# A change to a kernel

A Trainium2 kernel in Tile. Each change is traced through the code before it is run; then its result is given, and at the end why.

## The inputs

From the reference program:

~~~python
D_MODEL = 1024
BATCH = 1
SEQ = 1024
DEPTH = 2
GRID_W = 64
CTX_LEN = 256
HEAD_DIM = 64
A_HEADS = 4
A_VDIM = 2 * HEAD_DIM
A_WIDTH = A_HEADS * A_VDIM
B_HEADS = 8
B_KV_HEADS = 2
B_REP = B_HEADS // B_KV_HEADS
B_WIDTH = B_HEADS * HEAD_DIM
A_Q_COLS = A_HEADS * 2 * HEAD_DIM
A_K_COLS = A_HEADS * 2 * HEAD_DIM
A_V_COLS = A_WIDTH
B_Q_COLS = B_HEADS * HEAD_DIM
B_K_COLS = B_KV_HEADS * HEAD_DIM
B_V_COLS = B_KV_HEADS * HEAD_DIM
IN_COLS = A_Q_COLS + A_K_COLS + A_V_COLS + B_Q_COLS + B_K_COLS + B_V_COLS
IN_SPLITS = (A_Q_COLS,
             A_Q_COLS + A_K_COLS,
             A_Q_COLS + A_K_COLS + A_V_COLS,
             A_Q_COLS + A_K_COLS + A_V_COLS + B_Q_COLS,
             A_Q_COLS + A_K_COLS + A_V_COLS + B_Q_COLS + B_K_COLS)
MIX_WIDTH = A_WIDTH + B_WIDTH
CONV_WIDTH = 3
MLP_HIDDEN = 4 * D_MODEL
ROPE_THETA = 10000.0
ROPE_FREQS = HEAD_DIM // 4
Q_BLOCK = 128
N_EVEN = (DEPTH + 1) // 2
N_ODD = DEPTH // 2
N_MOD = 6
EPS = 1e-6
def setup_inputs(seed: int = 0) -> dict:
    key = jax.random.key(seed)
    ks = jax.random.split(key, 20)
    f32 = jnp.float32
    nrm = lambda k, shp: jax.random.normal(k, shp, f32)
    d = D_MODEL
    return {
        "x": nrm(ks[0], (BATCH, SEQ, d)),
        "c": nrm(ks[1], (BATCH, d)),
        "ctx": nrm(ks[2], (BATCH, CTX_LEN, d)),
        "c_ctx": nrm(ks[3], (d,)),
        "ada_w": nrm(ks[4], (DEPTH, d, N_MOD * d)) * (0.5 * d ** -0.5),
        "ada_b": nrm(ks[5], (DEPTH, N_MOD * d)) * 0.02,
        "attn_w_in": nrm(ks[6], (N_EVEN, d, IN_COLS)) * d ** -0.5,
        "attn_w_out": nrm(ks[7], (N_EVEN, MIX_WIDTH, d)) * (MIX_WIDTH ** -0.5 * DEEPNORM_BETA),
        "diff_lambda": nrm(ks[8], (N_EVEN, 4, HEAD_DIM)) * 0.1,
        "diff_subln_g": 1.0 + 0.02 * nrm(ks[9], (N_EVEN, A_VDIM)),
        "q_norm_g": 1.0 + 0.02 * nrm(ks[10], (N_EVEN, HEAD_DIM)),
        "k_norm_g": 1.0 + 0.02 * nrm(ks[11], (N_EVEN, HEAD_DIM)),
        "conv_w_in": nrm(ks[12], (N_ODD, d, 3 * d)) * d ** -0.5,
        "conv_w": nrm(ks[13], (N_ODD, CONV_WIDTH, d)) * CONV_WIDTH ** -0.5,
        "conv_b": nrm(ks[14], (N_ODD, d)) * 0.02,
        "conv_w_out": nrm(ks[15], (N_ODD, d, d)) * (d ** -0.5 * DEEPNORM_BETA),
        "mlp_w1": nrm(ks[16], (DEPTH, d, MLP_HIDDEN)) * d ** -0.5,
        "mlp_w2": nrm(ks[17], (DEPTH, MLP_HIDDEN, d)) * (MLP_HIDDEN ** -0.5 * DEEPNORM_BETA),
        "ln_g": 1.0 + 0.02 * nrm(ks[18], (DEPTH, 2, d)),
        "ln_b": 0.02 * nrm(ks[19], (DEPTH, 2, d)),
    }
def setup_inputs(seed=0):
    import zlib
    import numpy as np
    out = dict(_drawn_inputs(seed))
    spreads = {}
    factors = {'ctx': 6.614,
     'c_ctx': 3.755,
     'ada_b': 2.836,
     'diff_lambda': 8.0,
     'diff_subln_g': 46.993,
     'q_norm_g': 8.0,
     'k_norm_g': 22.656,
     'conv_b': 24.162}
    for name, (base, spread) in spreads.items():
        noise = np.random.default_rng([zlib.crc32(name.encode()), seed]).standard_normal(out[name].shape)
        drawn = base * np.exp(spread * noise) if base else spread * noise
        out[name] = __import__('jax').numpy.asarray(drawn.astype(out[name].dtype))
    for name, factor in factors.items():
        out[name] = (out[name] * factor).astype(out[name].dtype)
    return out
~~~

## The kernel

This version passes the check below. Parts that the changes do not touch are left out, as marked.

~~~python
import concourse.bass as bass
import concourse.tile as tile
from concourse import mybir
F32 = mybir.dt.float32
F32R = mybir.dt.float32r
AF = mybir.ActivationFunctionType
ALU = mybir.AluOpType
AX = mybir.AxisListType
PSUM = bass.MemoryType.PSUM
P = 128
D = 1024
T = 1024
H2 = 512
NJ = D // P
NT = T // P
CTX = 256
NC = CTX // P
KT = NC + NT
KEYS = KT * P
HID = 4096
ALPHA = 4.0 ** 0.25
EPS = 1e-6
LAM_INIT = 0.8 - 0.6
GROUPS = ((0, 4), (4, 4), (8, 2))
# ... lines 25 to 38 left out
class Trunk:
    def __init__(self, tc, aps):
        self.tc = tc
        self.nc = tc.nc
        self.__dict__.update(aps)
    def pool(self, name, bufs=1, side=None, space=None):
        kw = dict(name=name, bufs=bufs, reuse_waits="tile")
        if side:
            kw["side"] = side
        if space is not None:
            kw["space"] = space
        return self.tc.tile_pool(**kw)
# ... lines 51 to 55 left out
    def sub(self, eng, out, a, hi):
        return eng.tensor_tensor(out=out, in0=a, in1=hi.bitcast(F32), op=ALU.subtract)
    def rsqrt(self, y, a, v_in, eps):
        nc = self.nc
        nc.scalar.activation(y, v_in, AF.Ln, bias=eps)
        nc.scalar.activation(y, y, AF.Exp, scale=-0.5)
# ... lines 62 to 65 left out
    def build(self):
        nc = self.nc
        nc.scalar.preload_act_table_set("natural_log_exp_and_others")
        with self.pool("const") as cp:
            self.cp = cp
            self.constants()
            with self.pool("one", space=PSUM) as op, self.pool("dram", space=bass.MemoryType.DRAM) as dp:
                self.op, self.dp = op, dp
                self.main()
    def main(self):
        qop = self.pool("qo", bufs=9, side="right")
        self.qo = qop.__enter__()
# ... lines 78 to 82 left out
        self.kvp.__exit__(None, None, None)
        self.small(None)
        with self.pool("gemm") as gp, self.pool("psg", space=PSUM) as pp:
            self.gp, self.pp = gp, pp
# ... lines 87 to 92 left out
            self.mlp(1, (3, None))
            self.hpg.__exit__(None, None, None)
            self.small(None)
    def small(self, name):
        if getattr(self, "upg", None):
            self.upg.__exit__(None, None, None)
            self.upg = None
# ... lines 100 to 106 stand in the diff
        return self.big.tile([P, D], dt, name=name, tag="big", bufs=10)
    def bt_rows(self, name):
        return [x for _ in range(NC + NT >> 1) for t in [self.bt(name)] for x in (t[:, 0:512], t[:, 512:1024])]
    def one(self):
        return self.op.tile([P, 512], F32, name="one", tag="one", bufs=2)
    def constants(self):
        nc, cp = self.nc, self.cp
        self.cols_t = cols = cp.tile([P, N_COLS], F32, name="cols")
        nc.sync.dma_start(out=cols, in_=self.cols)
        self.ident = cp.tile([P, P], F32, name="ident")
        nc.sync.dma_start(out=self.ident, in_=self.ident_d)
# ... lines 118 to 122 left out
        nc.scalar.activation(self.act, cols[:, 0:16], AF.Exp, scale=-1.0)
        nc.vector.tensor_scalar(out=self.act, in0=self.act, scalar1=1.0, scalar2=None, op0=ALU.add)
        nc.vector.reciprocal(out=self.act, in_=self.act)
        nc.vector.tensor_tensor(out=self.act, in0=self.act, in1=cols[:, 0:16], op=ALU.mult)
# ... lines 127 to 131 left out
        self.sdiv = cp.tile([P, P], F32, name="sdiv")
        nc.vector.memset(self.sdiv, 1.0 / P)
        self.sepsm = cp.tile([P, P], F32, name="sepsm")
# ... lines 135 to 137 left out
        self.nlam = cp.tile([P, 1], F32, name="nlam")
# ... lines 139 to 148 left out
        self.subg = cp.tile([P, 1], F32, name="subg")
# ... lines 150 to 153 left out
    def rows(self, bc, v, eng="V"):
        nc = self.nc
        for hh in range(2):
            pt = self.one()
# ... lines 158 to 166 left out
    def ada_dot(self, raw, bc, out, junk):
        self.nc.vector.scalar_tensor_tensor(out=junk, in0=raw, scalar=1.0, in1=bc, op0=ALU.mult, op1=ALU.mult,
                                            accum_out=out)
    def project(self):
        nc = self.nc
        cols = self.cols_t
        p1 = self.pool("p1")
        pl = p1.__enter__()
        pps = self.pool("ps1", space=PSUM)
        pp = pps.__enter__()
        def ps():
            return pp.tile([P, 512], F32, name="ps", tag="ps", bufs=6)
# ... lines 179 to 181 left out
        def wpiece(k, c0, n, lo_eng):
            raw = pl.tile([P, 512], F32, name="wraw", tag="wraw", bufs=2)
# ... lines 184 to 199 left out
        cc = self.cp.tile([P, NJ, 32], F32, name="condc")
# ... lines 201 to 204 left out
        wv, xs, raws = [], [], {}
# ... lines 206 to 250 left out
        ch = [self.qo.tile([P, 4, CTX], F32R, name=f"ch{j}", tag="qo") for j in range(2)]
        cl = [self.qo.tile([P, 4, CTX], F32R, name=f"cl{j}", tag="qo") for j in range(2)]
# ... lines 253 to 259 left out
        self.vA = self.bt_rows("vA")
# ... lines 261 to 264 left out
        self.kA = self.bt_rows("kA")
        self.kB = kv.tile([P, KT, P], F32, name="kB")
# ... lines 267 to 308 left out
        def headnorm(z, heads, zn):
            n = heads * 64
            sq = zn
# ... lines 312 to 325 left out
        def ada_some(n):
            for _ in range(n):
                if ada_left:
                    i = ada_left.pop(0)
                    raw = self.qo.tile([P, D], F32, name="adar", tag="qo")
# ... lines 331 to 338 left out
        tiles = list(range(NC, KT)) + list(range(NC))
# ... lines 340 to 347 left out
        def rest_b(t, z):
# ... lines 349 to 351 left out
            dst = self.kB[:, t, :] if t < NC else zn
            nc.vector.tensor_tensor(out=dst.rearrange("p (h d) -> p h d", h=2), in0=zn.rearrange("p (h d) -> p h d", h=2),
                                    in1=qkg[:, 1, :].unsqueeze(1).broadcast_to([P, 2, 64]), op=ALU.mult)
            if t >= NC:
                rope_to(zn, t - NC, 2, [(self.kB[:, t, :], 0, 128)], tmpk(), zn)
# ... lines 357 to 360 left out
        self.qA = [self.qo.tile([P, NT, P], F32, name=f"qA{h}", tag="qo") for h in range(4)]
        swept(list(range(NC, KT)), chunk(0, 512, nc.vector), 512, queries_a)
        swept(tiles, chunk(2048, 256, nc.vector), 256, rest_b)
        gain_table(0)
        self.qB = [self.qo.tile([P, NT, P], F32, name=f"qB{h}", tag="qo") for h in range(4)]
        wq = chunk(1536, 512, nc.gpsimd)
        for t, z in zip(range(2), groups([NC, NC + 1], wq, 512)):
            queries_b(t, z)
        self.at = Attention(self)
        for t in range(2, NT):
# ... lines 371 to 377 stand in the diff
        with self.pool("p2") as pl:
# ... lines 379 to 392 stand in the diff
        return self.gp.tile([P, H2], dt, name=name, tag="w", bufs=40)
    def ring(self, name, dt=F32):
        return self.gp.tile([P, T], dt, name=name, tag="a", bufs=6)
    def hl(self, name):
        t = self.ring(name, F32R)
        return t[:, 0:H2], t[:, H2:T]
    def hw(self, name):
        return self.wt(name, F32R), self.wt(name, F32R)
    def ht(self, name="H"):
        return [self.hp.tile([P, H2], F32R, name=name, tag="H", bufs=32) for _ in range(2)]
    def raw(self, name="raw"):
        return self.hp.tile([P, T], F32, name=name, tag="raw", bufs=5)
    def tmp(self):
        return self.ut("tmp")
    def weight(self, src, early=False, gate=None):
        nc = self.nc
        raw = self.bt("raw") if early else self.raw()
        nc.sync.dma_start(out=raw, in_=src)
        if gate is not None:
# ... lines 412 to 429 left out
    def centre(self, li, h):
# ... lines 431 to 433 left out
        mean = self.total(sums, H2)
        mb = self.ut("mb")
        self.nc.scalar.copy(out=mb, in_=mean)
        for j in range(NJ):
            a = self.acc[j, h]
            self.eng(NORM[li, h]["sub"][j]).tensor_tensor(out=a, in0=a, in1=mb, op=ALU.subtract)
    def split(self, src, lo_eng, to=None):
        hi, lo = to or (self.ut("hh", F32R), self.ut("hl", F32R))
        self.nc.scalar.copy(out=hi, in_=src)
        self.sub(lo_eng, lo, src, hi)
        return hi, lo
    def eng(self, c):
        return self.nc.gpsimd if c == "P" else self.nc.vector
    def gemm_out(self, w, hid, mod, gcol, norm=None, segs=HALVES, first=False, hook=None):
# ... lines 448 to 461 left out
        for o, n in segs:
            h, c = o // H2, slice(o % H2, o % H2 + n)
            sums = {}
            for j in range(NJ):
# ... lines 466 to 472 left out
                sq = self.ut("sq")[:, 0:n]
# ... lines 474 to 489 left out
        for s, (t, _) in enumerate(sums.values()):
            self.nc.tensor.matmul(ps, lhsT=self.odiv, rhs=t, start=s == 0, stop=s == len(sums) - 1)
        return ps
    def out_proj(self, bigp, qop):
# ... lines 494 to 497 left out
        for c in range(2):
            hid = {}
            for h in range(2):
                for k in range(4):
                    hid[k, h] = self.split(self.oT[c * 4 + k][:, h * H2:(h + 1) * H2], self.nc.vector,
                                           self.hl("hid") if h * 4 + k < 6 else None)
            if c == 1:
                bigp.__exit__(None, None, None)
                qop.__exit__(None, None, None)
                self.hpg = self.pool("hp", side="right")
                self.hp = self.hpg.__enter__()
            self.gemm_out(ws[c], hid, self.m0, 16, (0, (self.m0, 3)) if c == 1 else None, SEGMENTS[0] if c == 1 else HALVES,
                          hook=self.hook(0, c == 1))
    def hook(self, li, last):
        return {(2, 0): lambda: self.centre(li, 1)} if last else {(5, 1): lambda: self.centre(li, 0)}
    def acc_init(self):
        nc = self.nc
        for j in range(NJ):
            for h in range(2):
# ... lines 517 to 531 stand in the diff
        li, nxt = norm
        def L(key):
            return NORM[li, h][key]
        g = cols[:, C_LNG + li * 8:C_LNG + li * 8 + 8]
        b = cols[:, C_LNB + li * 8:C_LNB + li * 8 + 8]
        ag = self.aln[:, li * 8:li * 8 + 8]
        ab = self.aln[:, 32 + li * 8:32 + li * 8 + 8]
        if nxt is not None and h == 0 and c.start == 0:
            m, s0 = nxt
            gb = self.gb = self.cp.tile([P, 16], F32, name=f"gb{li}")
            sc = m[:, (s0 + 1) * 8:(s0 + 2) * 8]
            nc.vector.scalar_tensor_tensor(out=gb[:, 0:8], in0=sc, scalar=1.0, in1=g, op0=ALU.add, op1=ALU.mult)
            nc.vector.scalar_tensor_tensor(out=gb[:, 8:16], in0=sc, scalar=1.0, in1=b, op0=ALU.add, op1=ALU.mult)
            nc.vector.tensor_tensor(out=gb[:, 8:16], in0=gb[:, 8:16], in1=m[:, s0 * 8:s0 * 8 + 8], op=ALU.add)
        gb = getattr(self, "gb", None)
        var = self.total(sums, n)
        y, a = self.ut("y")[:, 0:n], self.ut("a")[:, 0:n]
        self.rsqrt(y, a, var, self.eps)
        for j in range(NJ):
            acc = self.acc[j, h][:, c]
            if nxt is None and L('hi')[j] == "D":
# ... lines 553 to 555 left out
                t0 = h * H2 + c.start
# ... lines 557 to 559 left out
            if nxt is None:
# ... lines 561 to 566 left out
                t0 = h * H2 + c.start
# ... lines 568 to 577 left out
            hi, lo = [t[:, c] for t in self.h[j, h]]
# ... lines 579 to 583 left out
                self.eng(L("hi")[j]).tensor_copy(out=hi, in_=x)
# ... lines 585 to 588 left out
        self.nc.scalar.activation(acc, acc, AF.Identity, bias=ab[:, j:j + 1], scale=ag[:, j:j + 1])
# ... lines 590 to 652 left out
    def combine(self, k):
        nc = self.nc
        gb = self.gb
        x = {}
        for kk in (k, k + 4):
            for h in range(2):
                x[kk - k, h] = self.tmp()
                nc.scalar.activation(x[kk - k, h], self.acc[kk, h], AF.Identity, bias=gb[:, 8 + kk:9 + kk], scale=gb[:, kk:kk + 1])
        t1 = self.tmp()
        nc.vector.tensor_tensor(out=t1, in0=x[0, 1], in1=x[0, 0], op=ALU.subtract)
        t3, t2, t4 = x[0, 1], x[4, 1], x[4, 0]
        nc.vector.tensor_tensor(out=t3, in0=x[4, 1], in1=x[0, 1], op=ALU.subtract)
        nc.vector.tensor_tensor(out=t2, in0=x[4, 1], in1=t1, op=ALU.subtract)
        nc.vector.tensor_tensor(out=t4, in0=x[4, 0], in1=t2, op=ALU.subtract)
        for i, (n, t) in enumerate(((2, t2), (3, t3), (1, t1), (4, t4))):
            if n == 3:
                hl = self.ht("T3")
            else:
                hl = self.hw(f"T{n}")
            self.split(t, self.eng('VPVP'[i]), hl)
            self.h[f"T{n}", k] = hl
    def quarters(self, srcs, done, between=None):
        nc = self.nc
        raws = []
        for src in srcs:
# ... lines 678 to 682 left out
        s1, s2 = s[:, 0:H2], s[:, H2:T]
# ... lines 684 to 694 left out
        ps3, p22 = both(raws[1])
# ... lines 696 to 710 left out
        nc.scalar.copy(out=c11, in_=x)
# ... lines 712 to 716 left out
        nc.scalar.copy(out=c12, in_=x)
        y = product(ps1, lambda k: h["T1", k])
        c22 = self.tmp()
        nc.scalar.copy(out=c22, in_=y)
# ... lines 721 to 733 left out
        q, parts, bparts, ps = {}, {}, {}, {}
        add, sub = ALU.add, ALU.subtract
        slots = [0]
# ... lines 737 to 768 left out
        def ahead(n):
            x, p = seq[n]
            if n == 0:
                for pp in pairs:
                    load("a11", pp)
                for pp in pairs:
                    load("a21", pp)
                    load("a22", pp)
            if x == 6:
                load("a12", p)
            if x == 4:
                load("a22", p, "a22r")
            if p % 2 == 0:
                make_b(x, p // 2)
            make_a(x, p)
# ... lines 784 to 831 left out
    def conv(self):
        nc = self.nc
        cols = self.cols_t
# ... lines 835 to 842 left out
        def convolve(j, u):
            y = [self.tmp() for _ in range(2)]
            w = [cols[:, C_CW + i * 8 + j:C_CW + i * 8 + j + 1] for i in range(3)]
            def add(o, i, c):
                nc.vector.scalar_tensor_tensor(out=o, in0=i, scalar=w[c], in1=o, op0=ALU.mult, op1=ALU.add)
# ... lines 848 to 856 left out
        def first(x, h):
            ps = self.gemm_in(ws[x], h * H2)
            if 8 <= x < 16:
                keep(x, h, ps)
            elif x >= 16:
                t = z[x - 8, h]
                nc.vector.tensor_tensor(out=t, in0=ps, in1=t, op=ALU.mult)
            elif (x, "y") in z:
                y = z[x, "y"][h]
                nc.vector.tensor_tensor(out=y, in0=ps, in1=y, op=ALU.mult)
                self.leave(y, x, h)
            else:
                keep(x, h, ps)
# ... lines 870 to 895 left out
        for j in range(2, NJ, 2):
            def values(i, h, c, src):
                kept(c, src)
                z[8 + j + i, h] = c
            def products(i, h, c, src):
                times(src, z[8 + j + i, h], c)
                z[16 + j + i, h] = c
            def gates(i, h, c, src):
                times(src, y[i][h], c)
                self.leave(c, j + i, h)
            self.quarters([self.cw_in[8 + j], self.cw_in[9 + j]], values)
            self.quarters([self.cw_in[16 + j], self.cw_in[17 + j]], products)
            y = [convolve(j + i, [z[16 + j + i, h] for h in range(2)]) for i in range(2)]
            self.quarters([self.cw_in[j], self.cw_in[j + 1]], gates)
        self.small("x")
        self.gq = []
        self.dense_out(self.cw_out, self.m1, 16, (2, (self.m1, 3)))
# ... lines 913 to 1082 stand in the diff
        self.at, self.t, self.nc, self.one = at, t, t.nc, t.one
        self.ones = at.pl.tile([P, 64], F32, name="ones")
        t.nc.gpsimd.memset(self.ones, 1.0)
        self.q, self.q2, self.k = {}, {}, {}
# ... lines 1087 to 1164 stand in the diff
            self.pv[j] = self.pp.tile([P, 512], F32, name="pv", tag="pv", bufs=1)
        pt = self.pt.pop((j, kt))
        for s in range(2):
            nc.tensor.matmul(self.pv[j][s * 64:(s + 1) * 64, :], lhsT=t.vB[:, kt, g * 64:(g + 1) * 64], rhs=pt[:, s, :],
                             start=kt == 0, stop=kt == KT - 1, tile_position=(0, s * 64))
    def finish(self, j):
# ... lines 1171 to 1222 stand in the diff
def _layout(x, c, ctx, c_ctx, ada_w, ada_b, attn_w_in, attn_w_out, diff_lambda, diff_subln_g, q_norm_g, k_norm_g,
            conv_w_in, conv_w, conv_b, conv_w_out, mlp_w1, mlp_w2, ln_g, ln_b):
    import numpy as np
    def a(v):
        return np.asarray(v)
    def cols(v):
        return a(v).reshape(-1, P).T
# ... lines 1230 to 1233 left out
    tok = np.arange(T)
    pos = np.stack([tok // 64, tok % 64], axis=-1).astype(f)
# ... lines 1236 to 1238 left out
    ct = np.stack([cos, cos], axis=2).reshape(T, 64)
    st = np.stack([-sin, sin], axis=2).reshape(T, 64)
    rope = np.stack([ct, st]).reshape(2, NT, P, 64).transpose(2, 0, 1, 3).reshape(P, 2 * NT * 64)
    packed = np.concatenate([cols(c), cols(c_ctx), cols(ada_b), cols(ln_g), cols(ln_b), cols(conv_w), cols(conv_b),
                             cols(diff_subln_g)], axis=1)
    arrays = dict(
        xT=a(x)[0].T, ctxT=a(ctx)[0].T, cols=packed, adaT=a(ada_w).transpose(0, 2, 1), w_in=a(attn_w_in)[0],
        w_out=a(attn_w_out)[0], lam=a(diff_lambda).reshape(1, 256),
# ... lines 1247 to 1252 left out
def kernel(**inputs):
# ... lines 1254 to 1258 left out
    aps = {n: nc.dram_tensor(f"in_{n}", v.shape, F32, kind="ExternalInput").ap() for n, v in arrays.items()}
    aps["out"] = nc.dram_tensor("out_0", (D, T), F32, kind="ExternalOutput").ap()
# ... lines 1261 to 1264 left out
~~~

## The check

Each version is built for the chip and then run in the instruction-level simulator with its race detector on. The run must end, and the outputs must be finite and agree with the reference within bounds. A version can fail by a data race, a semaphore race, a deadlock, NaN or inf, wrong values, a read of memory that it has not written, or a refusal by the build. The simulator fills memory that was never written with NaN and refuses most reads of bytes that still belong to an earlier tile. Tile gives a tile its slot at its first write; tiles of one tag take their slots in the order in which the code first writes them, while other ready work may be reordered; a deadlock over slots is found when the kernel is built.

## Change 1, to the kernel above

~~~diff
--- before.py
+++ after.py
@@ -100,7 +100,7 @@
         if name:
             self.upg = self.pool(name)
             self.up = self.upg.__enter__()
-            self.nu = dict(u=23, x=11, v=11)[name]
+            self.nu = dict(u=27, x=11, v=11)[name]
     def ut(self, name, dt=F32):
         return self.up.tile([P, 512], dt, name=name, tag="u", bufs=self.nu)
     def bt(self, name, dt=F32):
@@ -371,7 +371,9 @@
             z = groups([NC + t], wq, 512, [self.one()] if t == NT - 1 else None)[0]
             queries_b(t, z)
             if t == 3:
-                self.at.units[0].prepare()
+                for s, g in ((0, 0), (0, 1), (0, 2), (1, 0), (1, 1), (1, 2)):
+                    self.at.keys(0, s, g)
+                self.at.queries(0, 0)
         pps.__exit__(None, None, None)
         p1.__exit__(None, None, None)
     def attend(self):
@@ -379,14 +381,6 @@
             self.oT = []
             self.at.pl = pl
             self.at.build()
-    def rsqrt0(self, y, a, v):
-        nc = self.nc
-        nc.scalar.activation(y, v, AF.Ln)
-        nc.scalar.activation(y, y, AF.Exp, scale=-0.5)
-        nc.scalar.activation(a, y, AF.Square)
-        nc.vector.tensor_tensor(out=a, in0=a, in1=v, op=ALU.mult)
-        nc.vector.tensor_scalar(out=a, in0=a, scalar1=-0.5, scalar2=1.5, op0=ALU.mult, op1=ALU.add)
-        nc.vector.tensor_tensor(out=y, in0=y, in1=a, op=ALU.mult)
     def ps(self):
         return self.pp.tile([P, H2], F32, name="ps", tag="ps", bufs=6)
     def wt(self, name, dt=F32):
@@ -517,15 +511,11 @@
                 a = self.acc[j, h] = self.wt("acc")
                 nc.sync.dma_start(out=a, in_=self.xT[j * P:(j + 1) * P, h * H2:(h + 1) * H2])
                 nc.vector.tensor_scalar(out=a, in0=a, scalar1=ALPHA, scalar2=None, op0=ALU.mult)
-    def first_weights(self):
-        raws = [self.bt("wfr") for _ in range(2)]
-        self.w_first = []
-        for k in range(4):
-            raw = raws.pop(0) if raws else self.bt("wfr")
-            hi, lo = [self.bt(n, F32R) for n in ("wfh", "wfl")]
-            self.nc.sync.dma_start(out=raw, in_=self.w_out[k * P:(k + 1) * P, :])
-            self.split(raw, self.nc.vector, (hi, lo))
-            self.w_first.append([(hi[:, f * P:(f + 1) * P], lo[:, f * P:(f + 1) * P]) for f in range(NJ)])
+    def first_weights(self, k):
+        raw, hi, lo = self.bt("wfr"), self.bt("wfh", F32R), self.bt("wfl", F32R)
+        self.nc.sync.dma_start(out=raw, in_=self.w_out[k * P:(k + 1) * P, :])
+        self.split(raw, self.nc.vector, (hi, lo))
+        self.w_first.append([(hi[:, f * P:(f + 1) * P], lo[:, f * P:(f + 1) * P]) for f in range(NJ)])
     def layer_norm(self, norm, h, c, n, sums):
         nc = self.nc
         cols = self.cols_t
@@ -913,170 +903,178 @@
 class Attention:
     def __init__(self, tr):
         self.t, self.nc, self.one = tr, tr.nc, tr.one
-        self.units = [UnitA(self, h, b) for h in range(4) for b in range(4)]
-    def kstack(self, src):
+        self.k, self.q, self.e, self.s, self.mx, self.sm, self.tr, self.pt = {}, {}, {}, {}, {}, {}, {}, {}
+    def keys(self, h, s, g):
         t, nc = self.t, self.nc
-        pieces = []
-        for g0, gn in GROUPS:
-            k1, k2 = t.ut("k1", F32R), t.ut("k2", F32R)
-            tr = self.one()
-            for i in range(gn):
-                nc.tensor.transpose(tr[0:64, i * P:(i + 1) * P], src[g0 + i], t.ident)
-            n = gn * P
-            nc.scalar.copy(out=k1[0:64, 0:n], in_=tr[0:64, 0:n])
-            t.sub(nc.vector, k2[0:64, 0:n], tr[0:64, 0:n], k1[0:64, 0:n])
-            for k in (k1, k2):
-                nc.sync.dma_start(out=k[64:128, 0:n].bitcast(F32), in_=k[0:64, 0:n].bitcast(F32))
-            pieces.append((k1, k2))
-        return pieces
-    def qstack(self, src, t0):
+        g0, gn = GROUPS[g]
+        n = gn * P
+        if g == 2 and s == 1:
+            full = self.k[h, 2]
+        else:
+            full = [t.ut(f"k{i}", F32R) for i in (1, 2)]
+            if g == 2:
+                self.k[h, 2] = full
+        c = slice(n, 2 * n) if g == 2 and s == 1 else slice(0, n)
+        k1, k2 = [x[:, c] for x in full]
+        self.k.setdefault((h, "m", s), []).append((k1, k2))
+        tr = self.one()
+        for i in range(gn):
+            nc.tensor.transpose(tr[0:64, i * P:(i + 1) * P], t.kA[g0 + i][:, h * P + s * 64:h * P + s * 64 + 64], t.ident)
+        nc.scalar.copy(out=k1[0:64, :], in_=tr[0:64, 0:n])
+        t.sub(nc.vector, k2[0:64, :], tr[0:64, 0:n], k1[0:64, :])
+        for k in (k1, k2):
+            nc.sync.dma_start(out=k[64:128, :].bitcast(F32), in_=k[0:64, :].bitcast(F32))
+    def queries(self, h, b):
         t, nc = self.t, self.nc
-        q = [t.ut(f"q{s}", F32R) for s in range(2)]
+        q = self.q[h, b] = [t.ut(f"q{s}", F32R) for s in range(2)]
         tr = self.one()
         for i in range(4):
-            nc.tensor.transpose(tr[:, i * P:(i + 1) * P], src[:, t0 + i, :], t.ident)
+            nc.tensor.transpose(tr[:, i * P:(i + 1) * P], t.qA[h][:, b * 4 + i, :], t.ident)
         for s in range(2):
             r, o = slice(s * 64, s * 64 + 64), slice(64 - s * 64, 128 - s * 64)
             nc.scalar.activation(q[s][r, :], tr[r, :], AF.Copy, scale=0.125)
             nc.vector.scalar_tensor_tensor(out=q[s][o, :], in0=tr[r, :], scalar=0.125,
                                            in1=q[s][r, :].bitcast(F32), op0=ALU.mult, op1=ALU.subtract)
-        return q
-    def softmax(self, q, c, k):
-        nc, pl = self.nc, self.pl
-        s = self.pp.tile([P, 1536], F32, name="s", tag="s", bufs=2)
-        for (g0, gn), (k1, k2) in zip(GROUPS, k):
+    def scores(self, n, m):
+        nc = self.nc
+        h, c = n // 8, slice(n % 4 * P, (n % 4 + 1) * P)
+        s = self.s[n, m] = self.pp.tile([P, 1536], F32, name="s", tag="s", bufs=2)
+        q = self.q[h, n % 8 // 4][m]
+        for (g0, gn), (k1, k2) in zip(GROUPS, self.k[h, "m", m]):
             o = s[:, g0 * P:(g0 + gn) * P]
-            nc.tensor.matmul(o, lhsT=q[:, c], rhs=k1[:, 0:gn * P], start=True, stop=False)
-            nc.tensor.matmul(o, lhsT=q[:, c], rhs=k2[:, 0:gn * P], start=False, stop=True)
-        mx = pl.tile([P, 1], F32, name="mx", bufs=4)
+            nc.tensor.matmul(o, lhsT=q[:, c], rhs=k1, start=True, stop=False)
+            nc.tensor.matmul(o, lhsT=q[:, c], rhs=k2, start=False, stop=True)
+        mx = self.mx[n, m] = self.pl.tile([P, 1], F32, name="mx", bufs=4)
         nc.vector.reduce_max(out=mx, in_=s[:, 0:KEYS], axis=AX.X, negate=True)
-        e = pl.tile([P, KEYS], F32, name="e", tag="e", bufs=6)
-        sm = pl.tile([P, 1], F32, name="sm", bufs=6)
-        nc.scalar.activation(e, s[:, 0:KEYS], AF.Exp, bias=mx, accum_out=sm)
-        return e, sm
-    def transposed(self, e, pt, i):
+    def exponentials(self, n, m):
+        e = self.e[n, m] = self.pl.tile([P, KEYS], F32, name="e", tag="e", bufs=7)
+        sm = self.sm[n, m] = self.s0[:, n:n + 1] if m == 0 else self.pl.tile([P, 1], F32, name="sm", bufs=4)
+        self.nc.scalar.activation(e, self.s.pop((n, m))[:, 0:KEYS], AF.Exp, bias=self.mx.pop((n, m)), accum_out=sm)
+    def combine(self, n):
+        nc = self.nc
+        s0, s1, e0, e1 = self.sm.pop((n, 0)), self.sm.pop((n, 1)), self.e[n, 0], self.e.pop((n, 1))
+        cc = self.pl.tile([P, 1], F32, name="cc", bufs=4)
+        nc.vector.reciprocal(out=cc, in_=s1)
+        nc.vector.scalar_tensor_tensor(out=cc, in0=cc, scalar=s0, in1=self.t.nlam, op0=ALU.mult, op1=ALU.mult)
+        for g, (g0, gn) in enumerate(GROUPS):
+            a, b = [x[:, g0 * P:(g0 + gn) * P] for x in (e0, e1)]
+            if g == 0:
+                nc.vector.scalar_tensor_tensor(out=a, in0=b, scalar=cc, in1=a, op0=ALU.mult, op1=ALU.add)
+            else:
+                nc.gpsimd.tensor_scalar(out=b, in0=b, scalar1=cc, scalar2=1.0, op0=ALU.mult, op1=ALU.mult)
+                nc.gpsimd.tensor_tensor(out=a, in0=a, in1=b, op=ALU.add)
+    def transposes(self, n, g):
+        g0, gn = GROUPS[g]
+        tr = self.tr[n, g] = self.one()
+        for k in range(gn):
+            self.nc.tensor.transpose(tr[:, k * P:(k + 1) * P], self.e[n, 0][:, (g0 + k) * P:(g0 + k + 1) * P], self.t.ident)
+        if g == 2:
+            self.e.pop((n, 0))
+    def copies(self, n, g):
+        gn = GROUPS[g][1]
+        pt = self.pt.setdefault(n // 2, [])
+        if n % 2 == 0:
+            pt.append(self.pl.tile([P, gn, 256], F32, name="pt", tag="pt", bufs=8) if gn == 4 else
+                      self.t.ut("pt").rearrange("p (k q) -> p k q", k=gn))
+        v = self.tr.pop((n, g))[:, 0:gn * P].rearrange("p (k q) -> p k q", q=P)
+        self.nc.scalar.copy(out=pt[g][:, 0:gn, n % 2 * P:(n % 2 + 1) * P], in_=v)
+    def values(self, u):
         t, nc = self.t, self.nc
-        for g, (g0, gn) in enumerate(GROUPS):
-            tr = self.one()
-            for k in range(gn):
-                nc.tensor.transpose(tr[:, k * P:(k + 1) * P], e[:, (g0 + k) * P:(g0 + k + 1) * P], t.ident)
-            if i == 0:
-                pt.append(self.pl.tile([P, gn, 256], F32, name="pt", tag="pt", bufs=8) if gn == 4 else
-                          t.ut("pt").rearrange("p (k q) -> p k q", k=gn))
-            o, v = pt[g][:, 0:gn, i * P:(i + 1) * P], tr[:, 0:gn * P].rearrange("p (k q) -> p k q", q=P)
-            nc.scalar.copy(out=o, in_=v)
+        h, b = u // 4, u % 4
+        pt = self.pt.pop(u)
+        pv = self.one()
+        for kt in range(KT):
+            nc.tensor.matmul(pv[:, 0:256], lhsT=t.vA[kt][:, h * P:(h + 1) * P], rhs=pt[kt // 4][:, kt % 4, :],
+                             start=kt == 0, stop=kt == KT - 1)
+        if b == 0:
+            t.oT.append(t.qo.tile([P, T], F32, name="ot", tag="qo"))
+        nc.scalar.copy(out=t.oT[h][:, b * 256:(b + 1) * 256], in_=pv[:, 0:256])
+    def scratch(self, name):
+        return self.pl.tile([P, KEYS], F32, name=name, tag="e", bufs=7)[:, 0:512]
+    def norm(self, n):
+        t, nc = self.t, self.nc
+        u = t.oT[n // 2][:, n % 2 * 512:(n % 2 + 1) * 512]
+        dg, sq = self.scratch("dg"), self.scratch("sq")
+        def squares():
+            nc.scalar.activation(sq, u, AF.Square)
+            for i in range(4):
+                s0 = self.s0[:, n * 4 + i:n * 4 + i + 1]
+                nc.gpsimd.tensor_scalar(out=dg[:, i * P:(i + 1) * P], in0=self.epsi, scalar1=s0, scalar2=s0,
+                                        op0=ALU.mult, op1=ALU.mult)
+            nc.gpsimd.tensor_tensor(out=dg, in0=dg, in1=sq, op=ALU.add)
+        def mean():
+            self.nrm = self.one()
+            nc.tensor.matmul(self.nrm, lhsT=t.sdiv, rhs=dg, start=True, stop=True)
+        def root():
+            nc.scalar.activation(sq, self.nrm, AF.Ln)
+            nc.scalar.activation(sq, sq, AF.Exp, scale=-0.5)
+            nc.scalar.activation(dg, sq, AF.Square)
+        def scale():
+            nc.vector.tensor_tensor(out=dg, in0=dg, in1=self.nrm, op=ALU.mult)
+            nc.vector.tensor_scalar(out=dg, in0=dg, scalar1=-0.5, scalar2=1.5, op0=ALU.mult, op1=ALU.add)
+            nc.vector.tensor_tensor(out=sq, in0=sq, in1=dg, op=ALU.mult)
+            nc.vector.scalar_tensor_tensor(out=u, in0=u, scalar=t.subg, in1=sq, op0=ALU.mult, op1=ALU.mult)
+        return squares, mean, root, scale
+    def misc(self, n):
+        h, i = divmod(n, 8)
+        if i == 1:
+            self.queries(h, 1)
+        if h < 3:
+            for s, g in {3: [(0, 0)], 4: [(0, 1)], 5: [(0, 2)], 6: [(1, 0)], 7: [(1, 1), (1, 2)]}.get(i, ()):
+                self.keys(h + 1, s, g)
+            if i == 6:
+                self.queries(h + 1, 0)
+        elif i in (3, 4, 5):
+            if i == 3:
+                self.grouped = Grouped(self)
+            self.grouped.keys(0, i - 3)
+        elif i == 6:
+            self.grouped.queries(0)()
+            self.t.w_first = []
+        elif i == 7:
+            self.t.first_weights(0)
     def build(self):
         t = self.t
-        units = self.units
-        steps = [(u, i) for u in units for i in range(2)]
-        n = len(steps)
+        self.s0 = self.pl.tile([P, 32], F32, name="s0")
+        self.epsi = self.pl.tile([P, P], F32, name="epsi")
+        self.nc.gpsimd.tensor_scalar(out=self.epsi, in0=t.ident, scalar1=P * EPS, scalar2=1.0, op0=ALU.mult, op1=ALU.mult)
+        n = 32
         psa = t.pool("ps2", space=PSUM)
         self.pp = psa.__enter__()
-        def prepare(k):
-            if k % 2 == 0 and 2 <= k + 2 < n:
-                units[k // 2 + 1].prepare()
-            elif k == n - 2:
-                self.grouped = Grouped(self)
-                self.grouped.prepare(0)
-        def weights(k):
-            if 0 <= k - 2 < n:
-                u, i = steps[k - 2]
-                u.weights(i)
-        def scores(k):
-            if k < n:
-                u, i = steps[k]
-                u.scores(i)
-        def values(k):
-            j = k - 2
-            if 0 <= j < n and j % 2 == 1:
-                units[j // 2].values()
-                if j == n - 1:
-                    t.first_weights()
-        def finish(k):
-            j = k - 4
-            if 0 <= j < n and j % 4 == 3:
-                units[j // 2].finish()
-        for k in range(n + 4):
-            if k == n:
-                psa.__exit__(None, None, None)
-                psb = t.pool("ps3", space=PSUM)
-                self.grouped.pp = psb.__enter__()
-            for f, offset in ((prepare, 200), (weights, 100), (scores, None), (values, 0), (finish, 0)):
-                if offset is None:
-                    f(k)
+        E = mybir.EngineType
+        with t.tc.manual_schedule(engines={E.PE, E.Activation, E.DVE}):
+            for k in range(n + 3):
+                if k == n:
+                    psa.__exit__(None, None, None)
+                    psb = t.pool("ps3", space=PSUM)
+                    self.grouped.pp = psb.__enter__()
+                a, b, c = 0 <= k - 3, k < n, 0 <= k - 2 < n
+                if b:
+                    self.scores(k, 0)
+                for g in (1, 2):
+                    if a:
+                        self.transposes(k - 3, g)
+                        self.copies(k - 3, g)
+                if b:
+                    self.scores(k, 1)
+                if 0 <= k - 1 < n:
+                    self.combine(k - 1)
+                if c:
+                    self.transposes(k - 2, 0)
+                if b:
+                    self.exponentials(k, 0)
+                if c:
+                    self.copies(k - 2, 0)
+                if b:
+                    self.exponentials(k, 1)
+                if k % 2 == 0 and k >= 4:
+                    self.values((k - 4) // 2)
+                if b:
+                    self.misc(k)
                 else:
-                    with t.tc.high_priority(offset=offset):
-                        f(k)
-            if k >= n:
-                self.grouped.first(k - n)
-        self.grouped.build()
+                    self.grouped.first(k - n)
+            self.grouped.build()
         psb.__exit__(None, None, None)
-class Unit:
-    def __init__(self, at, h, b):
-        self.at, self.h, self.b = at, h, b
-        self.e = {}
-    def prepare(self):
-        at, h, b, st = self.at, self.h, self.b, type(self).state
-        if b == 0:
-            self.keys()
-        if b % 2 == 0:
-            st["q"] = at.qstack(self.queries(), b * 2)
-        self.q, self.k = st["q"], st["k"]
-    def out(self):
-        st = type(self).state
-        if self.b == 0:
-            st["ot"] = self.at.t.qo.tile([P, T], F32, name="ot", tag="qo")
-            self.at.t.oT.append(st["ot"])
-        self.ot = st["ot"]
-        return self.ot[:, self.b * 256:(self.b + 1) * 256]
-    def cols(self, i):
-        return slice((self.b % 2) * 256 + i * P, (self.b % 2) * 256 + (i + 1) * P)
-class UnitA(Unit):
-    state = {}
-    def keys(self):
-        t, h = self.at.t, self.h
-        UnitA.state["k"] = [self.at.kstack([k[:, h * P + s * 64:h * P + s * 64 + 64] for k in t.kA]) for s in range(2)]
-    def queries(self):
-        return self.at.t.qA[self.h]
-    def scores(self, i):
-        at, t, nc, pl, c = self.at, self.at.t, self.at.nc, self.at.pl, self.cols(i)
-        e0, s0 = at.softmax(self.q[0], c, self.k[0])
-        e1, s1 = at.softmax(self.q[1], c, self.k[1])
-        cc = pl.tile([P, 1], F32, name="cc", bufs=4)
-        nc.vector.reciprocal(out=cc, in_=s1)
-        nc.vector.scalar_tensor_tensor(out=cc, in0=cc, scalar=s0, in1=t.nlam, op0=ALU.mult, op1=ALU.mult)
-        nc.vector.scalar_tensor_tensor(out=e0, in0=e1, scalar=cc, in1=e0, op0=ALU.mult, op1=ALU.add)
-        if self.b % 2 == 0 and i == 0:
-            UnitA.state["dg"] = pl.tile([P, 512], F32, name="dg", tag="dg", bufs=2)
-        self.dg = UnitA.state["dg"]
-        c2 = pl.tile([P, 1], F32, name="c2", bufs=4)
-        nc.vector.tensor_tensor(out=c2, in0=s0, in1=s0, op=ALU.mult)
-        nc.gpsimd.tensor_tensor(out=self.dg[:, c], in0=t.ident, in1=c2.broadcast_to([P, P]), op=ALU.mult)
-        self.e[i] = e0
-    def weights(self, i):
-        if i == 0:
-            self.pt = []
-        self.at.transposed(self.e.pop(i), self.pt, i)
-    def values(self):
-        at, t, nc, h, b = self.at, self.at.t, self.at.nc, self.h, self.b
-        pv = at.one()
-        for kt in range(KT):
-            nc.tensor.matmul(pv[:, 0:256], lhsT=t.vA[kt][:, h * P:(h + 1) * P], rhs=self.pt[kt // 4][:, kt % 4, :],
-                             start=kt == 0, stop=kt == KT - 1)
-        nc.scalar.copy(out=self.out(), in_=pv[:, 0:256])
-    def finish(self):
-        at, t, nc, pl = self.at, self.at.t, self.at.nc, self.at.pl
-        u = self.ot[:, (self.b - 1) * 256:(self.b + 1) * 256]
-        sq = t.ut("sq")
-        nc.scalar.activation(sq, u, AF.Square)
-        nrm = at.one()
-        nc.tensor.matmul(nrm, lhsT=t.sdiv, rhs=sq, start=True, stop=False)
-        nc.tensor.matmul(nrm, lhsT=t.sepsm, rhs=self.dg, start=False, stop=True)
-        v = t.ut("v2")
-        nc.scalar.copy(out=v, in_=nrm)
-        y = t.ut("y")
-        t.rsqrt0(y, sq, v)
-        nc.vector.scalar_tensor_tensor(out=u, in0=u, scalar=t.subg, in1=y, op0=ALU.mult, op1=ALU.mult)
 class Grouped:
     def __init__(self, at):
         t = at.t
@@ -1087,78 +1085,82 @@
         self.w = [t.ut("w").rearrange("p (i q) -> p i q", i=4) for _ in range(2)]
         for w in self.w:
             t.nc.gpsimd.memset(w, 0.0)
-        self.pt, self.sum, self.pv = {}, {}, {}
+        self.pt, self.sum, self.pv, self.mx = {}, {}, {}, {}
     def bank(self):
         return self.pp.tile([P, 512], F32, name="s", tag="s", bufs=5)
-    def kstack(self, src):
+    def keys(self, g, i):
         t, nc = self.t, self.nc
-        pieces = []
-        for g0, gn in GROUPS:
-            k1, k2 = t.ut("k1", F32R), t.ut("k2", F32R)
-            tr = self.one()
-            for i in range(gn):
-                nc.tensor.transpose(tr[0:64, i * P:(i + 1) * P], src[g0 + i], t.ident)
-            n = gn * P
-            nc.scalar.copy(out=k1[0:64, 0:n], in_=tr[0:64, 0:n])
-            t.sub(nc.vector, k2[0:64, 0:n], tr[0:64, 0:n], k1[0:64, 0:n])
-            nc.sync.dma_start(out=k1[64:128, 0:n].bitcast(F32), in_=k1[0:64, 0:n].bitcast(F32))
-            nc.gpsimd.tensor_copy(out=k2[64:128, 0:n], in_=self.ones[64:128, 0:1].broadcast_to([64, n]))
-            pieces.append((k1, k2))
-        return pieces
-    def prepare(self, j):
+        g0, gn = GROUPS[i]
+        n = gn * P
+        k1 = t.ut("k1", F32R)
+        k1, k2 = (k1, t.ut("k2", F32R)) if gn == 4 else (k1[:, 0:n], k1[:, n:2 * n])
+        tr = self.one()
+        for j in range(gn):
+            nc.tensor.transpose(tr[0:64, j * P:(j + 1) * P], t.kB[:, g0 + j, g * 64:(g + 1) * 64], t.ident)
+        nc.scalar.copy(out=k1[0:64, :], in_=tr[0:64, 0:n])
+        t.sub(nc.vector, k2[0:64, :], tr[0:64, 0:n], k1[0:64, :])
+        nc.sync.dma_start(out=k1[64:128, :].bitcast(F32), in_=k1[0:64, :].bitcast(F32))
+        nc.gpsimd.tensor_copy(out=k2[64:128, :], in_=self.ones[64:128, 0:1].broadcast_to([64, n]))
+        self.k.setdefault(g, []).append((k1, k2))
+    def queries(self, j):
         t, nc = self.t, self.nc
         p, b = j // 2, j % 2
-        if j % 4 == 0:
-            g = p // 2
-            self.k[g] = self.kstack([t.kB[:, i, g * 64:(g + 1) * 64] for i in range(KT)])
         q = self.q[j] = [t.ut(f"q{s}", F32R) for s in range(2)]
         q2 = self.q2[j] = [t.ut(f"q2{s}", F32R) for s in range(2)]
         tr = self.one()
         for i in range(4):
             nc.tensor.transpose(tr[:, i * P:(i + 1) * P], t.qB[p][:, b * 4 + i, :], t.ident)
-        for s in range(2):
-            r, o = slice(s * 64, s * 64 + 64), slice(64 - s * 64, 128 - s * 64)
-            nc.scalar.activation(q[s][r, :], tr[r, :], AF.Copy, scale=0.125)
-            nc.scalar.activation(q2[s][0:64, :], tr[r, :], AF.Copy, scale=0.125)
-            nc.vector.scalar_tensor_tensor(out=q[s][o, :], in0=tr[r, :], scalar=0.125,
-                                           in1=q[s][r, :].bitcast(F32), op0=ALU.mult, op1=ALU.subtract)
+        def rest():
+            for s in range(2):
+                r, o = slice(s * 64, s * 64 + 64), slice(64 - s * 64, 128 - s * 64)
+                nc.scalar.activation(q[s][r, :], tr[r, :], AF.Copy, scale=0.125)
+                nc.scalar.activation(q2[s][0:64, :], tr[r, :], AF.Copy, scale=0.125)
+                nc.vector.scalar_tensor_tensor(out=q[s][o, :], in0=tr[r, :], scalar=0.125,
+                                               in1=q[s][r, :].bitcast(F32), op0=ALU.mult, op1=ALU.subtract)
+        return rest
     def maximum(self, j, i, s):
         nc = self.nc
-        c = 64 - s * 64
-        mx = self.at.pl.tile([P, 4], F32, name="mx3", bufs=4)
+        if j not in self.mx:
+            self.mx[j] = self.at.pl.tile([P, 4, 2, 3], F32, name="mx3", bufs=2)
+        mx = self.mx[j]
         for g, ((g0, gn), (k1, _)) in enumerate(zip(GROUPS, self.k[j // 4])):
             o = self.bank()
             nc.tensor.matmul(o[:, 0:gn * P], lhsT=self.q[j][s][:, i * P:(i + 1) * P], rhs=k1[:, 0:gn * P], start=True,
                              stop=True)
-            nc.vector.reduce_max(out=mx[:, g:g + 1], in_=o[:, 0:gn * P], axis=AX.X)
-        nc.vector.reduce_max(out=self.w[j % 2][:, i, c:c + 1], in_=mx[:, 0:3], axis=AX.X, negate=True)
+            nc.vector.reduce_max(out=mx[:, i, 1 - s, g:g + 1], in_=o[:, 0:gn * P], axis=AX.X)
+        if (i, s) == (3, 1):
+            w = self.w[j % 2].rearrange("p i (s c) -> p i s c", s=2)[:, :, :, 0]
+            nc.vector.reduce_max(out=w, in_=mx, axis=AX.X, negate=True)
     def shifts(self, j):
         nc = self.nc
         tr = self.one()
         for i in range(4):
             nc.tensor.transpose(tr[:, i * P:(i + 1) * P], self.w[j % 2][:, i, :], self.t.ident)
-        for s in range(2):
-            o, v = self.q2[j][s][64:128, :], tr[64 - s * 64:128 - s * 64, :]
-            if s == 0:
-                nc.scalar.copy(out=o, in_=v)
-            else:
-                nc.vector.tensor_copy(out=o, in_=v)
+        def rest():
+            for s in range(2):
+                o, v = self.q2[j][s][64:128, :], tr[64 - s * 64:128 - s * 64, :]
+                if s == 0:
+                    nc.scalar.copy(out=o, in_=v)
+                else:
+                    nc.vector.tensor_copy(out=o, in_=v)
+        return rest
     def exponentials(self, j, kt):
         nc, pl = self.nc, self.at.pl
         k1, k2 = self.k[j // 4][kt // 4]
         c = slice(kt % 4 * P, (kt % 4 + 1) * P)
         pt = self.pt[j, kt] = pl.tile([P, 2, 512], F32, name="pt", tag="pt", bufs=8)
         if kt == 0:
-            self.sum[j] = pl.tile([P, KEYS], F32, name="e", tag="e", bufs=6)
+            self.sum[j] = pl.tile([P, KEYS], F32, name="e", tag="e", bufs=7)
         for s in range(2):
             o = self.bank()
             nc.tensor.matmul(o, lhsT=k1[:, c], rhs=self.q[j][s], start=True, stop=False)
             nc.tensor.matmul(o, lhsT=k2[:, c], rhs=self.q2[j][s], start=False, stop=True)
             nc.scalar.activation(pt[:, s, :], o, AF.Exp)
-        f = self.sum[j][:, 0:1024].rearrange("p (s q) -> p s q", s=2)
+    def add(self, j, kt):
         if kt > 0:
-            eng = nc.gpsimd if kt < 7 else nc.vector
-            eng.tensor_tensor(out=f, in0=self.pt[j, 0] if kt == 1 else f, in1=pt, op=ALU.add)
+            f = self.sum[j][:, 0:1024].rearrange("p (s q) -> p s q", s=2)
+            eng = self.nc.gpsimd if kt < 8 else self.nc.vector
+            eng.tensor_tensor(out=f, in0=self.pt[j, 0] if kt == 1 else f, in1=self.pt[j, kt], op=ALU.add)
     def values(self, j, kt):
         t, nc, g = self.t, self.nc, j // 4
         if kt == 0:
@@ -1171,52 +1173,83 @@
         t, nc = self.t, self.nc
         if j % 2 == 0:
             t.oT.append(t.qo.tile([P, T], F32, name="ot", tag="qo"))
-        o = t.oT[-1][:, j % 2 * 512:(j % 2 + 1) * 512]
-        nc.scalar.copy(out=o, in_=self.pv[j])
+        nc.scalar.copy(out=t.oT[4 + j // 2][:, j % 2 * 512:(j % 2 + 1) * 512], in_=self.pv[j])
     def divide(self, j):
         t, nc = self.t, self.nc
-        o = t.oT[-1][:, j % 2 * 512:(j % 2 + 1) * 512]
+        o = t.oT[4 + j // 2][:, j % 2 * 512:(j % 2 + 1) * 512]
+        r, a = self.at.scratch("r"), self.at.scratch("ra")
         sm = self.one()
         for s in range(2):
             nc.tensor.matmul(sm[s * 64:(s + 1) * 64, :], lhsT=self.ones, rhs=self.sum[j][:, s * 512:(s + 1) * 512],
                              start=True, stop=True, tile_position=(0, s * 64))
-        r, a = t.ut("r"), t.ut("ra")
-        nc.scalar.activation(r, sm, AF.Ln)
-        nc.scalar.activation(r, r, AF.Exp, scale=-1.0)
-        nc.vector.tensor_tensor(out=a, in0=sm, in1=r, op=ALU.mult)
-        nc.vector.scalar_tensor_tensor(out=r, in0=a, scalar=2.0, in1=r, op0=ALU.subtract, op1=ALU.mult)
-        nc.vector.scalar_tensor_tensor(out=o, in0=o, scalar=-1.0, in1=r, op0=ALU.mult, op1=ALU.mult)
+        def inverse():
+            nc.scalar.activation(r, sm, AF.Ln)
+            nc.scalar.activation(r, r, AF.Exp, scale=-1.0)
+        def scale():
+            nc.vector.tensor_tensor(out=a, in0=sm, in1=r, op=ALU.mult)
+            nc.vector.scalar_tensor_tensor(out=r, in0=a, scalar=2.0, in1=r, op0=ALU.subtract, op1=ALU.mult)
+            nc.vector.scalar_tensor_tensor(out=o, in0=o, scalar=-1.0, in1=r, op0=ALU.mult, op1=ALU.mult)
+        return inverse, scale
     def first(self, k):
-        with self.t.tc.high_priority(offset=60):
-            for m in range(k * 4, min(8, k * 4 + 4)):
-                self.maximum(0, m // 2, m % 2)
-            if k == 1:
-                self.shifts(0)
-        if k == 1:
-            self.prepare(1)
+        for m in range(k * 4, min(8, k * 4 + 4)):
+            self.maximum(0, m // 2, m % 2)
+        if k == 0:
+            self.queries(1)()
+        if k == 2:
+            self.shifts(0)()
     def build(self):
-        n = 8 * KT
-        for k in range(n + 5):
-            j, kt = divmod(k, KT)
-            if k < n:
-                if kt == 7 and j + 2 < 8:
-                    self.prepare(j + 2)
-                self.exponentials(j, kt)
-                if j < 7:
-                    self.ahead(j + 1, kt)
-            if 0 <= k - 2 < n:
-                j, kt = divmod(k - 2, KT)
-                self.values(j, kt)
-                if kt == KT - 1:
-                    self.finish(j)
-            if k >= 5 and (k - 5) % KT == KT - 1:
-                self.divide((k - 5) // KT)
-    def ahead(self, j, m):
-        with self.t.tc.high_priority(offset=40):
-            if m < 8:
-                self.maximum(j, m // 2, m % 2)
-            if m == 8:
-                self.shifts(j)
+        todo = {}
+        def at(r, place, f):
+            todo.setdefault((r, place), []).append(f)
+        def do(r, place):
+            for f in todo.pop((r, place), ()):
+                f()
+        def later(r, place, f, *rest):
+            def run():
+                parts = f()
+                for i, part in enumerate(parts if isinstance(parts, tuple) else (parts,)):
+                    x = r * 3 + place + 2 * (i + 1)
+                    at(x // 3, x % 3, part)
+            at(r, place, run)
+        for j in range(8):
+            if j < 7:
+                for m in range(8):
+                    at(5 * j + m // 2, m % 2, lambda j=j, m=m: self.maximum(j + 1, m // 2, m % 2))
+                later(5 * j + 4, 0, lambda j=j: self.shifts(j + 1))
+            if j < 6:
+                later(5 * j + 2, 2, lambda j=j: self.queries(j + 2))
+            if j == 2:
+                for i in range(3):
+                    at(5 * j + i, 2, lambda i=i: self.keys(1, i))
+            def norm(j=j):
+                squares, mean, root, scale = self.at.norm(j)
+                squares()
+                return mean, root, scale
+            later(5 * j + 2, 0, norm)
+            later(5 * j + 6, 2, lambda j=j: self.divide(j))
+            if 0 < j < 4:
+                at(3 * j, 1, lambda j=j: self.t.first_weights(j))
+        n = 8 * 5
+        for r in range(n + 3):
+            j, p = divmod(r, 5)
+            if r < n:
+                self.exponentials(j, 2 * p)
+            do(r, 0)
+            if r < n:
+                self.exponentials(j, 2 * p + 1)
+            do(r, 1)
+            if 0 < r <= n:
+                jj, pp = divmod(r - 1, 5)
+                for i in range(2):
+                    self.values(jj, 2 * pp + i)
+                if pp == 4:
+                    self.finish(jj)
+            if r < n:
+                for i in range(2):
+                    self.add(j, 2 * p + i)
+            do(r, 2)
+        for r, place in sorted(todo):
+            do(r, place)
 def body(tc, **aps):
     Trunk(tc, aps).build()
 _NAMES = ("xT", "ctxT", "cols", "adaT", "w_in", "w_out", "lam", "qkg", "cw_in", "cw_out", "w1", "w2", "rope", "ident_d", "adaN")
~~~

### Trace

**Step 1, the hunks.**
- `small`: tag "u" goes from 23 to 27 slots.
- `project`: `units[0].prepare()` becomes six `keys(0, s, g)` and `queries(0, 0)`.
- `rsqrt0` goes.
- `first_weights` takes one k per call: three "big" tiles each.
- `Attention` is rewritten: "e" goes to 7 slots, the row sums move to `s0` [P,32], `epsi` is new, and part of `combine` goes to GpSimd.
- PE, Activation and DVE are put under `manual_schedule`.
- `norm` moves from head attention into `Grouped.build`.
- `Unit` and `UnitA` go.
- `Grouped`: `keys`, `queries`, `shifts`, `divide` are split into parts; `mx3` becomes [P,4,2,3].
- `Grouped.build` gets a `todo` table keyed by round and place.

**Step 2, slots of "u".** Do 27 cover the peak? A head's keys take 2+2+2+2+2 = 10 tiles, because group 2 of s=1 uses the second half of s=0's tile. At i=7 there are 10 old keys, 10 new keys, `q(h,1)` 2, `q(h+1,0)` 2 and the small `pt` 1, which makes 25. In the grouped phase there are `w` 2, keys 5+5 and three query sets of 4, which makes 24. Both fit. The byte total of SBUF cannot be formed, since the pools of the left-out lines are unknown.

**Step 3, key pieces.** `c = slice(n, 2 * n)` with n=256 is columns 256..511 for s=1, and 0..255 for s=0. The call order (0,2) before (1,2) holds in `project` and in `misc` (i=5, then i=7), so `self.k[h, 2]` exists. `scores` zips three pieces with GROUPS, in order g0, g1, g2. No stale bytes.

**Step 4, loop A, trips k=0, 10, 34.** At k=0 only scores, exponentials and `misc(0)` run. At k=10, `transposes(7,1)`, copy, `transposes(7,2)`, copy each use a "one" bank and drain it at once. Then `transposes(8,0)` and its copy follow `exponentials(10,0)`, which needs only `scores(10,0)` and its maximum, both earlier in program order. At k=34, `copies(31,1)` and `copies(31,2)` precede `values(15)`. Tag "s" has 2 slots: `scores(k,0)` waits for `exponentials(k-1,0)`, which is earlier. Of "e", four are live at most, against 7. The list `pt` is filled g0 at k=n+2, g1 and g2 at k=n+3, so its index matches. This loop drains.

**Step 5, combine and norm arithmetic.** GpSimd computes b·cc·1.0 and a+b, both in SBUF, so the no-PSUM rule is kept. In `norm`, `dg` = diag(P·EPS·s0²)+sq goes through `sdiv` = 1/P and gives mean(sq)+EPS·s0². The column `n * 4 + i` is 8h+4·half+i, the one `exponentials` wrote. Values agree, provided `sepsm`, whose fill is left out, held EPS.

**Step 6, "big" tiles.** `first_weights(0)` at k=31 needs 3 of 10. `kA` (5 tiles) was last read by `keys(3, ...)` at k=23, so three are free. `vA` is done at k=34, before `first_weights(1)` at round 3. At the end there are eight live parts plus a raw, nine of ten. Fits.

**Step 7, maxima.** `mx[:, i, 1 - s, g:g + 1]` maps s=0 to column 64 of `w`, as `c = 64 - s * 64` did. The final reduce is [P,4,2,3] to [P,4,2]. All 24 columns are written by m=0..7 before (3,1) reduces.

**Step 8, "one" in `Grouped.build`.** Tag "one" has `bufs=2`. How many are open now that reads are deferred? With position x = 3r+place, a part i runs at x+2(i+1).
- `later(5 * j + 6, 2, ... divide(j))`, j=0: `sm` is written at x=20 (round 6, place 2). `inverse` is at 22, and `scale`, the last reader of `sm`, at 24 (round 8, place 0).
- `later(5 * j + 2, 2, ... queries(j + 2))`, j=1: `tr` is written at x=23 (round 7, place 2), and its reader `rest` is at 25 (round 8, place 1).
- `later(5 * j + 2, 0, norm)`, j=1: `squares` is at 21, and `mean` at 23 writes `self.nrm`.

At round 7, place 2, `queries` was registered up front and `mean` was appended at run time, so the order is `tr`, then `nrm`. That is a third "one" tile while `sm` and `tr` are both unread.

**Step 9, does the third wait resolve?** An overlap of three is harmless if DVE can reach the releasing read without PE. PE's next instruction is `matmul(self.nrm, ...)`, which needs `sm` or `tr` released.
- Round 8, on PE behind it: `exponentials(1, 6)`, then the list at (8, 0).
- That list: `at(5 * j + m // 2, m % 2, ...)` with j=1, m=6 put `maximum(2, 3, 0)` there in the first loop. The `scale` of `divide(0)` was appended only during round 6, so it comes second.
- DVE order is thus `reduce_max` of `maximum(2,3,0)`, then `tensor_tensor(out=a, in0=sm, in1=r, ...)`.
- The `reduce_max` needs matmuls that stand behind the `nrm` matmul on PE.
- The other exit, `rest` of `queries(3)` at (8,1), is later still on both ACT and DVE. On ACT it also stands behind the exponentials of round 8, whose matmuls are behind `nrm`.

So PE waits for DVE (or ACT), and these wait for PE. The Trainium skill's PSUM page states that ScalarE and VectorE queues are strict FIFO and that matmuls start in program order, so once issued in this order nothing can pass.

**Step 10, could the order differ?** All three engines are named in `tc.manual_schedule(engines={E.PE, E.Activation, E.DVE})`, whose name says that the written order is kept. Its body is not shown. "one" tiles are first written in code order in any case, so `nrm` cannot go ahead of `tr`. Round 2 (j=0) escapes because no `divide` is open yet. For j=1 to 5 the pattern repeats.

**Step 11, remaining places.** Tag "pv" with one slot: `finish(j)` precedes the next `values(j+1, 0)`. Tag "pt" with 8: two per round, read one round later. Tag "qo" with 9: four `qB`, four head outputs and one for `oT[4]`; `oT[5]` follows the release of `qB[0]`. No further cycle.

**Step 12, weighing.** The three-tile overlap in "one" at round 7 closes a cycle PE → DVE → PE under the written order, and it is met when the kernel is built. No other fault was found. The reservation is that the manual schedule could allow some reordering. The forecast is a deadlock over PSUM slots.

Verdict before the run: it deadlocks (chance of passing: 12 in 100).

### Result

The version deadlocked.

~~~text
DeadlockException: Deadlock detected!
Tile one_5135 (needed by I-5136, InstMatmult from kernel.py::1007) is waiting for a slot of tag 'one' (without tag= or offset=, a tile's tag is its name) of pool 'one' (bufs=2); all of that tag's slots are held by one_5071, one_5130.
If the tiles on a line above must be live at the same time, raise bufs= for their tag or give some of them another tag.
  line 1294, in kernel: with tile.TileContext(nc) as tc:
~~~

## Trying a fix

Steps 8 and 9 found it. In the message, one_5071 is the open `sm`, one_5130 the `tr` of `queries(3)`, and one_5135 the `self.nrm` written by InstMatmult 5136 at line 1007. The same overlap meets `keys(1, 2)` in round 12. A repair must move one holder away.

~~~diff
--- before.py
+++ after.py
@@ -1218,5 +1218,5 @@
                 later(5 * j + 4, 0, lambda j=j: self.shifts(j + 1))
             if j < 6:
-                later(5 * j + 2, 2, lambda j=j: self.queries(j + 2))
+                later(5 * j, 0, lambda j=j: self.queries(j + 2))
             if j == 2:
                 for i in range(3):
~~~

With positions counted from 15j, `queries` now holds a bank over 0 to 2, `divide` over 5 to 9, `norm` over 8 to 12 and `shifts` over 12 to 14, so at most two overlap. The `keys(1, i)` tiles at 2, 5 and 8 of j=2 are drained at once beside one other. The earlier query set still makes 24 of 27 "u" slots, since set j-1 is finished. The risk is a later fault, in values or races, that the deadlock hid. Chance of passing: 77 in 100.

The patched version passed the check.

The run confirms that the deadlock is gone; the patched version was not run on a chip. The patch cures the fault and keeps the change; it gives up only the late start of `queries(j + 2)`, whose query tiles are held longer. The overlap at `keys(1, 2)`, cleared by the same line, was never met alone. "must move one holder away" is too strong: for round 7, moving `mean` later would also do.

## Why change 1 failed

The rule: when the queue order is fixed and all `bufs` slots of a tag are held, the next tile's first write can go on only if the last use of one of the holders does not need, directly or through its own queue, any work queued behind that write. The limit is in the code and the message, the fixed order is read from the name of `tc.manual_schedule`, whose body is not printed, and the deadlock agrees with it. Before the change, `prepare`, `shifts` and `divide` each wrote and read their "one" tile within one call.

On a chip. The build stops while the instructions are being ordered, so no program exists and nothing reaches a chip.

The trace in hindsight. The forecast of a deadlock was right, and steps 8 and 9 decided it: their positions and the order at (8,0) recount correctly.

Step 11 is false: "No further cycle". `keys(1, 2)` runs at (12,2), after `queries(4)`, with the last read of `sm` of `divide(1)` still to come at x=39. At (13,0) `maximum(3, 3, 0)` precedes that `scale`, so PE and DVE would wait on each other there too. No run reached it; the patched version has `queries(4)` drained by x=32.

Step 10's doubt over the unprinted body of `manual_schedule` is settled as far as this deadlock goes: no reordering escaped it. Step 5's condition on the left-out fill of `sepsm` is not needed for the check: the patched version agrees with the reference within bounds. Step 4 misstates the order at k=10: `transposes(8,0)` is written before `exponentials(10,0)`, and only its copy follows; this closes no cycle. Step 1 is too broad on the row sums: only those of m=0 move to `s0`, while those of m=1 stay in "sm" tiles. Step 8 calls `sm` unread at x=23, though `inverse` read it at x=22; what holds its slot is the last read, at x=24.

To carry over. When a change fixes the written order and defers reads of a tag with few slots, list each tile's first write and last read as schedule positions, across all interleaved helpers and in queue order within one position. Wherever more than `bufs` overlap, check whether every releasing read needs, or sits behind, work that the blocked engine has yet to do.
